# A change to a kernel

A Trainium2 kernel in raw Bass. Each change is traced through the code before it is run; then its result is given, and at the end why.

## The inputs

From the reference program:

~~~python
D_MODEL = 1024
BATCH = 1
SEQ = 512
DEPTH = 1
ATTN_HEADS = 8
HEAD_DIM = 64
ATTN_WIDTH = ATTN_HEADS * HEAD_DIM
MOBA_BLOCK = 256
MOBA_TOPK = 3
MOBA_QCHUNK = 128
REL_BUCKETS = 32
REL_MAX_DISTANCE = 2048
GMLP_WIDTH = D_MODEL // 2
GMLP_GROUPS = 8
GMLP_GROUP_DIM = GMLP_WIDTH // GMLP_GROUPS
GMLP_CHUNK = 128
PEER_HEADS = 8
PEER_NKEYS = 128
PEER_EXPERTS = PEER_NKEYS * PEER_NKEYS
PEER_QDIM = 128
PEER_HALF = PEER_QDIM // 2
PEER_TOPK = 16
PEER_TOKCHUNK = 128
IN_WIDTH = 3 * ATTN_WIDTH + 2 * GMLP_WIDTH + 2 * D_MODEL
NORM_EPS = 1e-6
NEG_INF = -1e30
kernel_name = "hybrid_moba_gmlp_peer_block"
_drawn_inputs = setup_inputs
def setup_inputs(seed: int = 0) -> dict:
    key = jax.random.key(seed)
    ks = jax.random.split(key, 24)
    f32 = jnp.float32
    L = DEPTH
    def nrm(k, shape, scale):
        return jax.random.normal(k, shape, f32) * scale
    return {
        "x": nrm(ks[0], (BATCH, SEQ, D_MODEL), 1.0),
        "c": nrm(ks[1], (BATCH, D_MODEL), 1.0),
        "ada_w": nrm(ks[2], (L, D_MODEL, 6 * D_MODEL), 0.5 * D_MODEL ** -0.5),
        "ada_b": nrm(ks[3], (L, 6 * D_MODEL), 0.02),
        "pre_g1": 1.0 + nrm(ks[4], (L, D_MODEL), 0.02),
        "post_g1": 1.0 + nrm(ks[5], (L, D_MODEL), 0.02),
        "w_in": nrm(ks[6], (L, D_MODEL, IN_WIDTH), D_MODEL ** -0.5),
        "gmlp_ln_g": 1.0 + nrm(ks[7], (L, GMLP_WIDTH), 0.02),
        "gmlp_ln_b": nrm(ks[8], (L, GMLP_WIDTH), 0.02),
        "gmlp_w_s": nrm(ks[9], (L, GMLP_GROUPS, GMLP_CHUNK, GMLP_CHUNK), GMLP_CHUNK ** -0.5),
        "gmlp_b_s": 1.0 + nrm(ks[10], (L, GMLP_GROUPS, GMLP_CHUNK), 0.02),
        "rel_bias": nrm(ks[11], (REL_BUCKETS, ATTN_HEADS), 0.5),
        "w_branch_attn": nrm(ks[12], (L, ATTN_WIDTH, D_MODEL), ATTN_WIDTH ** -0.5),
        "w_branch_gmlp": nrm(ks[13], (L, GMLP_WIDTH, D_MODEL), GMLP_WIDTH ** -0.5),
        "w_out": nrm(ks[14], (L, D_MODEL, D_MODEL), D_MODEL ** -0.5),
        "pre_g2": 1.0 + nrm(ks[15], (L, D_MODEL), 0.02),
        "post_g2": 1.0 + nrm(ks[16], (L, D_MODEL), 0.02),
        "peer_w_query": nrm(ks[17], (L, D_MODEL, PEER_HEADS * PEER_QDIM), D_MODEL ** -0.5),
        "peer_sub_keys": nrm(ks[18], (L, 2, PEER_NKEYS, PEER_HALF), PEER_HALF ** -0.5),
        "peer_u": nrm(ks[19], (L, PEER_EXPERTS, D_MODEL), D_MODEL ** -0.5),
        "peer_v": nrm(ks[20], (L, PEER_EXPERTS, D_MODEL), D_MODEL ** -0.5),
    }
def setup_inputs(seed=0):
    import zlib
    import numpy as np
    out = dict(_drawn_inputs(seed))
    spreads = {}
    factors = {'gmlp_ln_g': 3.466, 'gmlp_ln_b': 3.648, 'gmlp_b_s': 2.87, 'post_g2': 8.0}
    for name, (base, spread) in spreads.items():
        noise = np.random.default_rng([zlib.crc32(name.encode()), seed]).standard_normal(out[name].shape)
        drawn = base * np.exp(spread * noise) if base else spread * noise
        out[name] = jnp.asarray(drawn.astype(out[name].dtype))
    for name, factor in factors.items():
        out[name] = (out[name] * factor).astype(out[name].dtype)
    return out
~~~

## The kernel

This version passes the check below. Parts that the changes do not touch are left out, as marked.

~~~python
from contextlib import ExitStack
import math
import numpy as np
import concourse.bass as bass
from concourse import mybir
P = 128
D = 1024
S = 512
NT = S // P
KD = D // P
HALF = 512
H, DH = 8, 64
# ... lines 13 to 16 left out
PH, NK, QD = 8, 128, 128
TOPK = 16
# ... lines 19 to 23 left out
U32 = mybir.dt.uint32
# ... lines 25 to 32 left out
SLOT = {block: (n + 1) % 2 for n, block in enumerate(BLOCKS[:N_IN])}
# ... lines 34 to 53 left out
GRP, XGRP = 4, 2
EXTRA = (1, 3)
PART = 3
ROWS = GRP + XGRP
DT = NT - 1
EX = P // 2
DS = DT * P - EX
STEP = 4
N_STEP = NK // STEP
RUN, AHEAD_AT = 16, 9
N_RUN = NK // RUN
BEGUN = 2
BEGUN_WITH = {61 + 2 * n: (n // 4, n % 4) for n in range(8)}
def is_ahead(c):
    return c % RUN == AHEAD_AT
def computed(n, c):
    runs, rest = divmod(c, RUN)
    return n * (RUN - 1) + (runs * (RUN - 1) + rest - (rest > AHEAD_AT))
def begun_early(n, c):
    return isinstance(n, int) and n == 0 and c < BEGUN
def split(n, c):
    return computed(n, c) - BEGUN
def turn(n, c):
    return n * (RUN // STEP) + (c // STEP + 1)
def u_turn(n, c):
    runs, rest = divmod(c, RUN)
    fewer = int(rest % STEP == AHEAD_AT % STEP)
    return n * (RUN // STEP - fewer) + (runs * (RUN // STEP - fewer) + rest // STEP + 1 - fewer * (rest > AHEAD_AT))
# ... lines 82 to 87 stand in the diff
    n = np.arange(2 * S) - (P - 1)
    exact = BUCKETS // 2
    nf = np.maximum(n, exact).astype(np.float32)
    large = exact + (np.log(nf / np.float32(exact)) / np.float32(math.log(MAX_DIST / exact))
                     * np.float32(BUCKETS - exact)).astype(np.int32)
    b = np.where(n < exact, n, np.minimum(large, BUCKETS - 1))
    hot = (np.arange(BUCKETS)[:, None] == b[None, :]) & (n >= 0)[None, :]
    return np.concatenate([hot, (n < 0)[None, :]]).astype(np.float32)
def beside(m):
    return fillers(4 + 3 * m, 7 + 3 * m)
def heads_of_bank(t):
    return 2 if t == 0 else 4
def in_order(h, i):
    return 8 * (h // 2) + 2 * i + h % 2 + 1
LATE_COLS = [("col", 1), ("col", 3)]
def begun(pairs):
    return [job for p in pairs if jobs_of(p)[1] for job in jobs_of(p)[0]]
JOBS, PLACES, _used = {}, {}, [0] * 8
def place(jobs, some):
    for n, job in enumerate(jobs):
        JOBS.setdefault(job, len(JOBS))
        b = some[n % len(some)]
        PLACES[job] = (b, _used[b])
        _used[b] += 1
# ... lines 112 to 136 left out
_rest = [("mT", t, f) for t in range(2) for f in range(2)] + [("y", 0, f) for f in range(2)] \
    + [("mT", t, f) for t in range(2, NT) for f in range(2)] + [("y", 1, f) for f in range(2)] \
    + [("h2T", 0, f) for f in range(2)] + [("pq", 0, 0), ("pq", 0, 1), ("sc", 0, 0), ("pq", 0, 2), ("sc", 0, 1)] \
    + [("pq", 0, 3), ("sc", 0, 2)] + [("h2T", 1, f) for f in range(2)] + [("sc", 0, 3)] \
    + [("pq", 1, f) for f in range(2)] + [("sc", 1, q) for q in range(4)] \
    + [("y", t, f) for t in range(2, NT) for f in range(2)] \
    + [("kT", 0)] + [("h2T", 2, f) for f in range(2)] + [("pq", 2, f) for f in range(2)] + [("h2T", 3, f) for f in range(2)]
place(_rest, HIGH + LOW)
BESIDE = [("sc", 2, q) for q in range(4)] + [("pq", 3, f) for f in range(2)] \
    + [("sc", 3, q) for q in range(4)] + [("kT", t) for t in range(1, DT)]
# ... lines 147 to 155 left out
def build(nc, x, c, ada_w, ada_b, rows_g, w_in, ln_gb, w_s, b_s, rel, w_branch, w_out, w_query, keys,
  u_exp, u_by_key, v_exp, hot, ident_in, anti_in, out):
    bias_dram = nc.dram_tensor("bias_scratch", [H, 2 * S], F32, kind="Internal").ap()
    ctx = ExitStack()
    with ctx:
# ... lines 161 to 192 left out
        kT = at("kT", 143.5, [P, NT, S])
# ... lines 194 to 198 left out
        ya_raw, yg_raw = kT, zu
# ... lines 200 to 211 left out
        h2T = at("h2T", 119.5, [P, KD, S])
# ... lines 213 to 215 left out
        top_i = at("top_i", 172, [P, 2 * PH, TOPK], U32)
# ... lines 217 to 229 left out
        def places_of(t):
            m = early if t == 0 else late
            return m[:, 0:384].bitcast(U32).rearrange("p (n h k) -> p n h k", n=3, h=PH), \
                m[:, 1024:1280].rearrange("p (n k) -> p n k", n=2 * PH)
        def digits_of(t):
            m = early if t == 0 else late
            words = m[:, 0:1024].bitcast(U32).rearrange("p (n k) -> p n k", n=4)
# ... lines 237 to 239 left out
        h2_hi = at("h2_hi", split_at, [P, KD, DS], F32R)
        h2_lo = at("h2_lo", split_at + 10, [P, KD, DS], F32R)
        picksT = at("picksT", 178.5, [P, 3, DS])
        h2x = at("h2x", 203.5, [P, D])
        idx_by = at("idx_by", 182.25, [P, NK // GRP, ROWS], U32)
# ... lines 245 to 251 left out
        hot2 = [at(f"hot2_{r}", kb, [P, 4, P]) for r, kb in enumerate((24, 26, 171.5, 32))]
# ... lines 253 to 257 left out
        w_row = at("w_row", 131.5, [P, STEP, DS])
# ... lines 259 to 262 left out
        gel = at("gel", 169.5, [P, 2, DS])
        gated = at("gated", 172.5, [P, 2, DS])
        g_both = at("g_both", 177, [P, 2, DS, 2], F32R)
# ... lines 266 to 269 left out
        a_out = [at(f"a_out{s}", 28 + 1.25 * s, [P, DS]) for s in range(3)]
        a_early = at("a_early", 32.5, [P, DS])
        h2T_kept = at("h2T_kept", 0, [P, KD, DS])
        gel_begun = [at(f"gel_begun{c}", 12 + 1.25 * c, [P, DS]) for c in range(BEGUN)]
# ... lines 274 to 279 left out
        idx_u, idx_v = tiny[:, 0:ROWS].bitcast(U32), tiny[:, ROWS:2 * ROWS].bitcast(U32)
# ... lines 281 to 317 left out
        def stored(eng, *jobs):
            for b, n in last_of(jobs).items():
                eng.wait_ge(bank_free[b], n)
        def multiplied(eng, *jobs):
            for b, n in last_of(jobs).items():
                eng.wait_ge(bank_full[b], n)
        def group(kind):
            return [j for j in JOBS if j[0] == kind]
# ... lines 326 to 343 left out
        merged, x_new, h2_ready, idx_ready = (sem(n) for n in ("merged", "x_new", "h2_ready", "idx_ready"))
        wq_in, expd_ready, h2_hi_done, h2_lo_done, picks_ready, hot1_act, hot2_pool, hots_dve, apart_done = (
            sem(n) for n in ("wq_in", "expd_ready", "h2_hi_done", "h2_lo_done", "picks_ready", "hot1_act",
# ... lines 347 to 359 left out
        h2x_in, ex_ready, ex_in, ex_placed = (sem(n) for n in ("h2x_in", "ex_ready", "ex_in", "ex_placed"))
# ... lines 361 to 372 left out
        DS_GROUPS = P // 4
        ALL_GROUPS = DS // 4
        v_rows_by = v_exp.rearrange("(i b) d -> b i d", b=NK)
        class Blocks:
            def __init__(self, array, axis):
                self.array, self.axis = array, axis
            def __getitem__(self, b):
                at_b = slice(b, b + 1) if isinstance(b, int) else bass.ds(b, 1)
# ... lines 381 to 385 left out
        a_dram = nc.dram_tensor("a_scratch", [N_RUN, P, DS], F32, kind="Internal").ap()
# ... lines 387 to 389 left out
        def pair_done(eng, p):
            jobs, _, last = jobs_of(p)
            if last:
                multiplied(eng, jobs[-1])
# ... lines 394 to 412 left out
        def _(sp):
# ... lines 414 to 463 left out
            multiplied(sp, *group("pv"))
            for t in range(NT):
                sp.dma_start(xr[:, t, :], x[0, t * P:(t + 1) * P, :]).then_inc(x_in[t], 16)
            multiplied(sp, *group("ba"), *group("bg"))
# ... lines 468 to 484 left out
            def load_gates(q, b):
                sp.dma_start(w_row[:, q, 0:DS - EX].rearrange("p (t n) -> p t n", t=SPLIT), w_rows[b]).then_inc(w_row_in[q], 16)
            def store_gates(t):
                sp.wait_ge(w_staged, DS_GROUPS * (t + 1))
# ... lines 489 to 502 left out
            sp.dma_start(h2T_kept, h2T[:, :, 0:DS]).then_inc(x_saved, 16)
            sp.wait_ge(scores_read, NT)
            for half in range(2):
                sp.dma_start(h2x[half * EX:(half + 1) * EX], h2[SPLIT][EX:P]).then_inc(h2x_in, 16)
            sp.wait_ge(picks_ready, SPLIT + 1)
            sp.wait_ge(ex_ready, 1)
            for half in range(2):
                rows, cut = slice(half * EX, (half + 1) * EX), slice(half * EX, (half + 1) * EX)
                sp.dma_start(ex_picks[rows, 0], starts[EX:P, cut]).then_inc(ex_in, 16)
                sp.dma_start(ex_picks[rows, 1], picks[SPLIT][EX:P, 2, cut]).then_inc(ex_in, 16)
# ... lines 513 to 517 left out
            sp.wait_ge(w_staged, DS_GROUPS * 2)
# ... lines 519 to 535 left out
            with sp.Fori(0, N_RUN - 1) as n:
# ... lines 537 to 552 left out
        def _(pool):
# ... lines 554 to 566 left out
            stored(pool, ("ext", 0), ("ext", 1))
            pool.dma_start(bias_dram, ext).then_inc(bias_out, 16)
            pool.wait_ge(bias_out, 16)
            multiplied(pool, *group("xT"))
# ... lines 571 to 581 left out
            multiplied(pool, *group("ba"))
# ... lines 583 to 585 left out
            pool.memset(one, 1.0).then_inc(pool_const, 1)
            link(pool.iota(lane_i, pattern=[[1, P]], base=0, channel_multiplier=0))
            pool.tensor_copy(lane, lane_i).then_inc(pool_const, 1)
            for k, t in NORMS[2 * NT:3 * NT]:
                norm(k, t)
            def gather(n, part, table, rows, ix, ix_set, landed):
                slots = slice(part * PART, (part + 1) * PART)
                at_n = slice(n, n + 1) if isinstance(n, int) else bass.ds(n, 1)
                pool.tensor_copy(ix[:, slots], idx_by[:, at_n, slots].rearrange("p o s -> p (o s)")).then_inc(ix_set[part], 1)
                pool.wait_ge(ix_set[part], n + 1)
                pool.nop().then_inc(pool_passed, 1)
                for s in range(part * PART, (part + 1) * PART):
                    pool.indirect_dma_start(out=rows[s], out_offset=None, in_=table,
                                            in_offset=bass.IndirectOffsetOnAxis(ap=ix[:, s:s + 1], axis=0))\
                        .then_inc(landed[part], 16)
            def gather_u(n, part):
                gather(n, part, u_exp, u_rows, idx_u, idx_u_set, u_rows_in)
            def gather_v(n, part):
                gather(n, part, v_exp, v_rows, idx_v, idx_v_set, v_rows_in)
            def gate_rows(n, g, to, token, some):
                slots = 2 if len(some) == 4 else 4
                if not isinstance(g, int) or g >= 2:
                    pool.wait_ge(w_full, g - (slots - 1))
                    pool.nop().then_inc(pool_passed, 1)
# ... lines 610 to 616 stand in the diff
                    pool.wait_ge(picks_copied, n + (1 - EARLY))
                    pool.nop().then_inc(pool_passed, 1)
                    four = four_picks
                for j in some:
                    ins = pool.tensor_scalar(to[:, j], lane, four[:, 0, j:j + 1], four[:, 1, j:j + 1],
                                             ALU.is_equal, ALU.mult)
                ins.then_inc(hot2_pool, 1)
            pool.wait_ge(pool_const, 2)
            stored(pool, ("kT", 0))
# ... lines 626 to 636 stand in the diff
            for part in range(2):
                gather_u(0, part)
            pool.wait_ge(x_saved, 16 * NT)
            pool.wait_ge(a_early_full, N_RUN)
            pool.wait_ge(a_full, BEGUN)
            gather_v(0, 0)
            pool.wait_ge(gated_done, BEGUN)
            gather_v(0, 1)
            def next_rows(n):
                for part in range(2):
                    pool.wait_ge(u_rows_used[part], n + 1)
                    pool.nop().then_inc(pool_passed, 1)
                    gather_u(n + 1, part)
                for part in range(2):
                    pool.wait_ge(v_rows_used[part], n + 1)
                    pool.nop().then_inc(pool_passed, 1)
                    gather_v(n + 1, part)
            with pool.Fori(0, N_STEP - 1) as n:
                next_rows(n)
            pool.wait_ge(y_squared, 1)
            link(pool.tensor_scalar(y_sq[:, 2 * DT:2 * DT + 1], y_sq[:, 2 * DT:2 * DT + 1], 1.0, D * EPS,
                                    ALU.mult, ALU.add))
            pool.tensor_tensor(y_rstd[:, DT:DT + 1], y_sq[:, 2 * DT:2 * DT + 1], mhalf, ALU.pow).then_inc(y_normed, 1)
            for t in range(DT):
# ... lines 661 to 665 left out
        def _(pe):
# ... lines 667 to 704 left out
            def pair(p, some=range(4)):
# ... lines 706 to 708 left out
                hi, lo = w_hi[hi_slot(p)], ring_lo[:, SLOT[block], 2 * q:2 * q + 2]
# ... lines 710 to 718 left out
                for j, job in enumerate(jobs):
# ... lines 720 to 723 left out
                    for c in range(2):
                        high, low = rows[c]
                        if block[0] == "in" and block[1] < 2:
                            terms = [(hi[:, c, cut], high), (hi[:, c, cut], low), (lo[:, c, cut], high)]
                        else:
                            terms = [(high[:, cut], hi[:, c]), (high[:, cut], lo[:, c]), (low[:, cut], hi[:, c])]
# ... lines 730 to 736 left out
            def logits(m, some):
                for i in some:
                    w = P * (i + 1)
                    o = [start("s", 2 * m + e, i) for e in range(2)]
                    for e in range(2):
                        rows = slice(DH * e, DH * e + DH)
                        full(pe.matmul(o[e][:, 0:w], qT[rows, m, i * P:(i + 1) * P], kT[rows, m, 0:w],
# ... lines 744 to 770 left out
            stored(pe, *[("in", b, j) for b in range(3) for j in range(4)])
# ... lines 772 to 782 left out
            def values(m):
                stored(pe, *[("pT", 2 * m + e, i) for e in range(2) for i in range(NT)])
# ... lines 785 to 820 left out
            def mixer_out(t):
                stored(pe, ("mT", t, 0), ("mT", t, 1))
# ... lines 823 to 831 left out
            stored(pe, ("mT", 1, 0), ("mT", 1, 1))
# ... lines 833 to 836 left out
            def h2_across(t):
                pe.wait_ge(h2_ready, t + 1)
                for f in range(2):
                    transposes(("h2T", t, f), [h2[t][:, (4 * f + k) * P:(4 * f + k + 1) * P] for k in range(4)])
            def query(t, n):
                f, j = divmod(n, heads_of_bank(t))
                o = start("pq", t, f) if j == 0 else bank("pq", t, f)
                for k in range(KD):
                    last = pe.matmul(o[:, j * P:(j + 1) * P], wq[:, n // 4, k, n % 4 * P:(n % 4 + 1) * P],
                                     h2T[:, k, t * P:(t + 1) * P], start=(k == 0), stop=(k == KD - 1))
                if j == heads_of_bank(t) - 1:
                    full(last, "pq", t, f)
            def match_keys(t, some=range(4)):
                for f in sorted({2 * q // heads_of_bank(t) for q in some}):
                    stored(pe, ("pq", t, f))
# ... lines 852 to 857 left out
            def picks_across(t):
                pe.wait_ge(picks_ready, t + 1)
                transposes(("kT", t), [picks[t][:, a, :] for a in range(3)])
            def across(t):
                h2_across(t)
                stored(pe, ("h2T", t, 0), ("h2T", t, 1))
            h2_across(0)
            mixer_part(1, 1, range(2, KD))
            stored(pe, ("h2T", 0, 0), ("h2T", 0, 1))
# ... lines 867 to 874 left out
            stored(pe, ("h2T", 1, 0), ("h2T", 1, 1))
# ... lines 876 to 880 left out
            picks_across(0)
# ... lines 882 to 885 left out
            stored(pe, *[j for j in JOBS if j not in BESIDE and JOBS[j] >= JOBS["h2T", 3, 1] - 7])
            def spread(g, place, ones, gates):
                if isinstance(g, int):
# ... lines 889 to 891 left out
                    pe.wait_ge(w_staged, g - 1)
                for j in range(4):
                    last = pe.matmul(banks[6 + place % 2][:, j * P:(j + 1) * P], ones[:, j], gates[:, j],
                                     start=True, stop=True)
                last.then_inc(w_full, 1)
            def first_ahead(k, part):
                o = banks[4 + k % 2][:, 0:DS]
                if part == 0:
                    pe.wait_ge(*early_landed(k))
                    if k >= 2:
                        pe.wait_ge(a_copied, k - 1)
                for d in (2 * part, 2 * part + 1):
                    last = pe.matmul(o, u_early[k % 4][:, d], h2T[:, d, 0:DS], start=(d == 0), stop=(d == KD - 1))
                if part == 3:
                    last.then_inc(a_early_full, 1)
            for g in range(EARLY):
                pe.wait_ge(hot1_act, g + 1)
                pe.wait_ge(hot2_pool, g + 1)
                spread(g, g, first_hot1[g % 2], first_hot2[g % 2])
                if g < len(WITH_GROUP):
                    step, t, n = WITH_GROUP[g]
                    if step == "query":
                        query(t, n)
                    else:
# ... lines 916 to 925 stand in the diff
                    pe.wait_ge(x_saved, 16 * (NT + 1))
                    pe.wait_ge(u_raw_in[c], 16)
                    pe.wait_ge(a_copied, N_RUN)
                for d in (2 * part, 2 * part + 1):
                    last = pe.matmul(o, u_raw[:, c, d], h2T_kept[:, d], start=(d == 0), stop=(d == KD - 1))
                if part == 3:
                    last.then_inc(a_full, 1)
            def four_groups(m):
                for q in range(4):
                    pe.wait_ge(hots_dve, m * 4 + (q - (EARLY - 1)))
                    if q % 2 == 1:
                        pe.wait_ge(hot2_pool, m * 2 + (EARLY // 2 + q // 2 + 1))
                    if q == 3:
                        pe.wait_ge(hot1_act, m + (EARLY - EARLY // 4 + 1))
                    spread(m * 4 + q, q, hot1[q], hot2[q])
# ... lines 941 to 947 stand in the diff
            def first(n, c):
                if is_ahead(c):
                    return
                j, r = n * RUN + c, c % 2
                pe.wait_ge(u_lo_done, split(n, c + 1))
                if not isinstance(j, int) or j >= 2:
                    pe.wait_ge(gel_done, j - 1)
                o = banks[6 + r][:, 0:DS]
                for k in range(KD):
                    pe.matmul(o, u_hi[:, r, k], h2_hi[:, k], start=(k == 0), stop=False)
                    pe.matmul(o, u_hi[:, r, k], h2_lo[:, k], start=False, stop=False)
                    last = pe.matmul(o, u_lo[:, r, k], h2_hi[:, k], start=False, stop=(k == KD - 1))
                last.then_inc(a_full, 1)
            def second(n, c):
                j, r = n * RUN + c, c % 2
                pe.wait_ge(v_lo_done, j + 1)
                pe.wait_ge(g_lo_done, j + 1)
                is_first, is_last = (isinstance(j, int) and j == n for n in (0, NK - 1))
                both = g_both[:, r, DS - EX:DS].rearrange("p t a -> p (t a)")
                for f in range(2):
                    o, half = banks[2 * (DT - 1) + f][:, :], slice(f * HALF, (f + 1) * HALF)
                    pe.matmul(o, both, v_hi[:, r, half], start=is_first, stop=False)
                    last = pe.matmul(o, both, v_lo[:, r, half], start=False, stop=is_last)
                if is_last:
                    last.then_inc(y_full, 1)
                for t in range(DT - 1):
                    hi, lo = (g_both[:, r, t * P:(t + 1) * P, a] for a in range(2))
                    for f in range(2):
                        o, half = banks[2 * t + f][:, :], slice(f * HALF, (f + 1) * HALF)
                        pe.matmul(o, hi, v_hi[:, r, half], start=is_first, stop=False)
                        pe.matmul(o, hi, v_lo[:, r, half], start=False, stop=False)
                        last = pe.matmul(o, lo, v_hi[:, r, half], start=False, stop=is_last)
# ... lines 980 to 983 left out
            pe.wait_ge(w_staged, ALL_GROUPS)
            pe.wait_ge(h2_lo_done, 1)
# ... lines 986 to 990 left out
            with pe.Fori(1, N_RUN - 1) as n:
# ... lines 992 to 1007 left out
        def _(act):
# ... lines 1009 to 1021 left out
            for f in range(2):
                o = take(act, "ext", f)
                act.activation(ext[:, f * HALF:(f + 1) * HALF], o[0:H, :], ACT.Copy).then_inc(free("ext", f), 1)
            for t in range(NT):
                act.wait_ge(rstd_ready, t + 1)
                act.activation(nat[:, t, :], xr[:, t, :], ACT.Copy, scale=rstd(0, t)).then_inc(xn_ready, 1)
            for t in range(NT):
                for f in range(2):
                    o = take(act, "xT", t, f)
                    act.activation(quads(xnT, t, f), four(o), ACT.Copy).then_inc(free("xT", t, f), 1)
            def high(p):
# ... lines 1033 to 1036 left out
                act.activation(w_hi[hi_slot(p)], ring[:, SLOT[block], 2 * q:2 * q + 2], ACT.Copy).then_inc(w_hi_done, 1)
            def rows_high(q):
                act.wait_ge(h_scaled, q + 1)
                act.activation(hT_hi[:, 2 * q:2 * q + 2], xnT[:, 2 * q:2 * q + 2], ACT.Copy).then_inc(h_hi_done, 1)
            def out_of_banks(b):
                for j in range(4):
                    o = take(act, "in", b, j)
                    done = free("in", b, j)
                    if b == 0:
                        act.activation(qT[:, j, :], o[:, :], ACT.Copy, scale=DH ** -0.5).then_inc(done, 1)
                    elif b < 3:
                        act.activation((kT, va)[b - 1][:, j, :], o[:, :], ACT.Copy).then_inc(done, 1)
# ... lines 1049 to 1086 left out
            multiplied(act, *group("gT"))
            for t in range(NT):
                act.activation(yg_raw[:, :, t * P:(t + 1) * P], four(bank("gT", t)), ACT.Copy)\
                    .then_inc(free("gT", t), 1)
            def probs_across(h):
                if h >= 2:
                    multiplied(act, ("pv", h - 2))
                for i in range(NT):
                    o = take(act, "pT", h, i)
                    w = P * (i + 1)
                    act.activation(pT[:, h % 2, 0:i + 1, i * P:(i + 1) * P],
                                   o[:, 0:w].rearrange("p (j q) -> p j q", j=i + 1), ACT.Copy)\
                        .then_inc(free("pT", h, i), 1)
            for m in range(H // 2):
# ... lines 1101 to 1111 left out
                for h in (2 * m, 2 * m + 1):
                    rows = slice(DH * (h % 2), DH * (h % 2) + DH)
                    o = take(act, "pv", h)
                    act.activation(ya_raw[rows, m, :], o[rows, :], ACT.Copy).then_inc(free("pv", h), 1)
# ... lines 1116 to 1118 left out
                stored(act, ("pv", 2 * m), ("pv", 2 * m + 1))
                act.activation(ya_hi[:, m], ya_raw[:, m], ACT.Copy).then_inc(ya_hi_done, 1)
# ... lines 1121 to 1123 left out
                if m < 2:
                    half = slice(2 * m, 2 * m + 2)
                    stored(act, *group("gT"))
                    act.activation(yg_hi[:, half], yg_raw[:, half], ACT.Copy).then_inc(yg_hi_done, 1)
            for p in range(38, 44):
                high(p)
            def merged_across(t):
                for f in range(2):
                    o = take(act, "mT", t, f)
                    act.activation(quads(mT, t, f), four(o), ACT.Copy, scale=0.5).then_inc(free("mT", t, f), 1)
            multiplied(act, ("pv", H - 1))
            merged_across(0)
            merged_across(1)
            def mixer_half(t, f):
                o = take(act, "y", t, f)
                act.activation(nat[:, t, f * HALF:(f + 1) * HALF], o[:, :], ACT.Copy).then_inc(free("y", t, f), 1)
            def mixer_out(t):
                mixer_half(t, 0)
                mixer_half(t, 1)
                stored(act, ("y", t, 0), ("y", t, 1))
# ... lines 1144 to 1155 left out
            multiplied(act, *group("ba"), *group("bg"))
# ... lines 1157 to 1162 left out
            def h2_across(t):
                for f in range(2):
                    o = take(act, "h2T", t, f)
                    act.activation(quads(h2T, t, f), four(o), ACT.Copy).then_inc(free("h2T", t, f), 1)
            def query(t, f):
                if t and f == 0:
                    multiplied(act, *[("sc", t - 1, q) for q in range(4)])
                o, w = take(act, "pq", t, f), heads_of_bank(t)
                act.activation(pqT[:, w * f:w * f + w, :], o[:, 0:w * P].rearrange("p (k t) -> p k t", k=w), ACT.Copy)\
                    .then_inc(free("pq", t, f), 1)
            def match_keys(t, some=range(4)):
# ... lines 1174 to 1177 left out
                for q in some:
                    o = take(act, "sc", t, q)
                    act.activation(scores[:, t % 2, 2 * q:2 * q + 2, :], o[:, :].rearrange("p (e k) -> p e k", e=2),
                                   ACT.Copy).then_inc(free("sc", t, q), 1)
            def picks_across(t):
                o = take(act, "kT", t)
                n = min(P, DS - t * P)
                act.activation(picksT[:, :, t * P:t * P + n],
                               o[:, 0:3 * P].rearrange("p (a t) -> p a t", a=3)[:, :, 0:n], ACT.Copy)\
                    .then_inc(free("kT", t), 1)
            h2_across(0)
            mixer_half(1, 1)
            stored(act, ("y", 1, 0), ("y", 1, 1))
# ... lines 1191 to 1209 left out
            picks_across(0)
# ... lines 1211 to 1213 left out
            def stage(g, r, t, at_token):
                act.wait_ge(w_full, g + 1)
                o = banks[6 + r][:, :].rearrange("p (t b) -> p b t", t=4)
                tokens = slice(at_token, at_token + 4) if isinstance(at_token, int) else bass.ds(at_token, 4)
                act.activation(staged[t][:, :, tokens], o, ACT.Copy).then_inc(w_staged, 1)
            def late_hots(m, t):
                n = m + (EARLY - EARLY // 4 + t * DS_GROUPS // 4 + 1)
# ... lines 1221 to 1226 left out
            def stages(t, lo, hi):
                with act.Fori(lo, hi) as m:
                    for r in range(4):
                        stage(m * 4 + (t * DS_GROUPS + r), r % 2, t, m * 16 + 4 * r)
# ... lines 1231 to 1244 left out
            act.wait_ge(h2_ready, NT)
            act.wait_ge(sq_ready, sq[0])
            multiplied(act, *group("y"))
            act.wait_ge(pool_const, 2)
            stored(act, ("kT", 0))
            first_hots(0)
            first_hots(1)
            query(2, 1)
            h2_across(3)
            for g in range(EARLY):
                stage(g, g % 2, 0, 4 * g)
                if g in AHEAD_OUT:
                    k = AHEAD_OUT[g]
                    act.wait_ge(a_early_full, k + 1)
                    if k >= 3:
                        act.wait_ge(a_saved, 16 * (k - 2))
                    act.activation(a_out[k % 3], banks[4 + k % 2][:, 0:DS], ACT.Copy).then_inc(a_copied, 1)
                if g + 2 < EARLY:
                    first_hots(g + 2)
                step, t, n = WITH_GROUP[g] if g < len(WITH_GROUP) else (None, 0, 0)
                if step == "query" and n in (3, 7):
                    query(t, n // 4)
                elif step == "match":
# ... lines 1268 to 1286 stand in the diff
                if is_ahead(c):
                    return
                j, q, r = n * RUN + c, c % STEP, c % 2
                act.wait_ge(u_raw_in[q], 16 * u_turn(n, c))
                if not isinstance(j, int) or j > BEGUN:
                    act.wait_ge(a_full, computed(n, c - 1))
                act.activation(u_hi[:, r], u_raw[:, q], ACT.Copy).then_inc(u_hi_done, 1)
            def gelu_begun(c):
                act.wait_ge(a_full, c + 1)
                act.activation(gel_begun[c], banks[4 + c][:, 0:DS], ACT.Gelu_apprx_tanh).then_inc(gel_done, 1)
            stages(2, 0, 2)
            act.wait_ge(w_upper_stored, 16)
            u_high(0, BEGUN)
            stages(2, 2, 3)
            gelu_begun(0)
            stages(2, 3, (ALL_GROUPS - 2 * DS_GROUPS) // 4)
            def v_high(n, c):
                j, q, r = n * RUN + c, c % STEP, c % 2
                act.wait_ge(v_raw_in[q], 16 * turn(n, c))
                if not isinstance(j, int) or j >= 2:
                    act.wait_ge(v_done, j - 1)
                act.activation(v_hi[:, r], v_raw[:, q], ACT.Copy).then_inc(v_hi_done, 1)
            def half_gates(n, c):
                j, q = n * RUN + c, c % STEP
                at_j = slice(j, j + 1) if isinstance(j, int) else bass.ds(j, 1)
                act.activation(w_row[:, q, DS - EX:DS], staged[SPLIT][:, at_j].rearrange("p o t -> p (o t)"), ACT.Copy)
            def block_step(n, c):
                b, r = n * RUN + c, c % 2
                if not begun_early(n, c):
# ... lines 1316 to 1319 left out
                    if not isinstance(b, int) or b >= 2:
                        act.wait_ge(gated_done, b - 1)
                    act.activation(gel[:, r], a_early if is_ahead(c) else banks[6 + r][:, 0:DS], ACT.Gelu_apprx_tanh)\
                        .then_inc(gel_done, 1)
                if not isinstance(b, int) or 0 < b and b + 2 < NK:
                    u_high(n, c + 2)
                act.wait_ge(gated_done, b + 1)
                if not isinstance(b, int) or b >= 2:
                    act.wait_ge(v_done, b - 1)
                act.activation(g_both[:, r, :, 0], gated[:, r], ACT.Copy).then_inc(g_hi_done, 1)
                if not isinstance(b, int) or b + 1 < NK:
# ... lines 1331 to 1336 left out
            act.wait_ge(w_staged, ALL_GROUPS)
# ... lines 1338 to 1340 left out
            def run(n):
                for c in range(RUN):
                    block_step(n, c)
                    first_rows = isinstance(n, int) and n == 0 and c < STEP
# ... lines 1345 to 1347 left out
            with act.Fori(1, N_RUN - 1) as n:
# ... lines 1349 to 1354 left out
            for f in range(2):
                act.activation(y_parts[:, f * HALF:(f + 1) * HALF], banks[2 * (DT - 1) + f][:, :], ACT.Copy)\
# ... lines 1357 to 1367 left out
        def _(dve):
# ... lines 1369 to 1382 left out
            stored(dve, ("colT",))
# ... lines 1384 to 1387 left out
            def with_gain(row):
                n, one, by = {2: (0, 0.0, ALU.add), 4: (1, 1.0, ALU.add), 5: (2, math.sqrt(D), ALU.mult)}[row]
                stored(dve, ("ada", 2 * row), ("ada", 2 * row + 1))
                dve.wait_ge(gains_in, 16)
                dve.scalar_tensor_tensor(mod(row), mod(row), one, gains[:, n], by, ALU.mult).then_inc(mods_ready, 1)
            def chunks(b):
                n = ADA_ORDER.index(b)
                s = sums[:, n % 2]
                if n >= 2:
                    a = ADA_ORDER[n - 2]
                    multiplied(dve, ("col", a) if a < ADA_COLS else ("ada", a))
# ... lines 1399 to 1420 left out
            def rows_low(q):
# ... lines 1422 to 1424 left out
                dve.tensor_tensor(hT_lo[:, two], xnT[:, two], hT_hi[:, two].bitcast(F32), ALU.subtract)\
                    .then_inc(h_lo_done, 1)
            def low(p):
# ... lines 1428 to 1430 left out
                dve.tensor_tensor(ring_lo[:, SLOT[block], two], ring[:, SLOT[block], two],
                                  w_hi[hi_slot(p)].bitcast(F32), ALU.subtract).then_inc(w_lo_done, 1)
            def zv_spread(t):
                stored(dve, ("in", 4, t))
                link(dve.bn_stats(bn(t), zv[:, t, :]))
                dve.bn_aggr(mv(t), bn(t)).then_inc(v_var, 1)
            def zv_normed(t):
                dve.wait_ge(v_rs, t + 1)
                link(dve.tensor_scalar(zv[:, t, :], zv[:, t, :], mv(t)[:, 0:1], v_rstd(t), ALU.subtract, ALU.mult))
# ... lines 1440 to 1445 left out
            stored(dve, *group("xT"))
# ... lines 1447 to 1487 left out
            stored(dve, *[("in", 3, t) for t in range(NT)])
# ... lines 1489 to 1498 left out
            def biased(m, some=range(NT)):
                if m and 0 in some:
                    multiplied(dve, *[("pT", 2 * m - 2 + e, i) for e in range(2) for i in range(NT)])
# ... lines 1502 to 1521 left out
            for m in range(H // 2):
# ... lines 1523 to 1530 left out
                dve.tensor_tensor(ya_lo[:, m], ya_raw[:, m], ya_hi[:, m].bitcast(F32), ALU.subtract).then_inc(ya_lo_done, 1)
# ... lines 1532 to 1534 left out
                if m < 2:
                    half = slice(2 * m, 2 * m + 2)
                    dve.wait_ge(yg_hi_done, m + 1)
                    dve.tensor_tensor(yg_lo[:, half], yg_raw[:, half], yg_hi[:, half].bitcast(F32), ALU.subtract)\
                        .then_inc(yg_lo_done, 1)
            stored(dve, *group("in"))
# ... lines 1541 to 1546 left out
            def merge(f):
                cut = slice(f * HALF, (f + 1) * HALF)
                for t in range(NT):
# ... lines 1550 to 1552 left out
                    stored(dve, ("ba", t, f), ("bg", t, f))
# ... lines 1554 to 1579 left out
            def settled():
                dve.wait_ge(dve_tick, ticks[0])
            def pick(t):
                side = [scores[:, t % 2, n // 2, (n % 2) * NK:(n % 2 + 1) * NK] for n in range(2 * PH)]
                place, top_f = places_of(t)
                for some in ([range(4 * q, 4 * q + 4) for q in range(4)] if t == 0 else [range(2 * PH)]):
                    stored(dve, *[("sc", t, q) for q in range(some[0] // 4, some[-1] // 4 + 1)])
# ... lines 1587 to 1589 left out
                    settled()
# ... lines 1591 to 1598 left out
                    settled()
# ... lines 1600 to 1606 left out
                    settled()
                for i0, i1, nj in ((0, CORNER, TOPK), (CORNER, TOPK, CORNER)):
                    lo, n = (0, CORNER * TOPK) if i0 == 0 else (CORNER * TOPK, CANDS - CORNER * TOPK)
                    shape = [P, PH, i1 - i0, nj]
                    by_side = top.rearrange("p (h a) k -> p h a k", a=2)
                    ins = dve.tensor_tensor(
                        cands[:, :, lo:lo + n].rearrange("p h (i j) -> p h i j", j=nj),
# ... lines 1614 to 1621 left out
                settled()
# ... lines 1623 to 1627 left out
                settled()
# ... lines 1629 to 1632 left out
                settled()
# ... lines 1634 to 1636 left out
                settled()
                if t >= 2:
                    dve.wait_ge(expd_ready, t - 1)
                tick(dve.tensor_tensor(shifted[:, t % 2].rearrange("p (h k) -> p h k", h=PH), best,
                                       best[:, :, 0:1].to_broadcast([P, PH, TOPK]), ALU.subtract))
# ... lines 1642 to 1644 left out
                settled()
# ... lines 1646 to 1649 left out
                settled()
# ... lines 1651 to 1654 left out
                settled()
                tick(dve.tensor_scalar(first, i_of, float(CORNER), float(CORNER * (TOPK - CORNER)),
                                       ALU.mult, ALU.add))
                settled()
                tick(dve.scalar_tensor_tensor(first, i_of, float(TOPK), first, ALU.mult, ALU.min))
                settled()
                tick(dve.tensor_tensor(j_of, place[:, 0], first, ALU.subtract))
                settled()
                for n in range(4):
                    tick(dve.tensor_scalar(ones_of[n], as_number, 3 - n, 1, ALU.logical_shift_right, ALU.bitwise_and))
                settled()
                wide, halves = [P, PH, TOPK, TOPK // 2], halves_of(t)
                for half in range(2):
# ... lines 1668 to 1671 left out
                    settled()
                    tick(dve.copy_predicated(to, at_half.rearrange("p (n k) -> p n k", n=PH).unsqueeze(3).to_broadcast(wide),
                                             top_f[:, sides, TOPK // 2:TOPK].unsqueeze(2).to_broadcast(wide)))
                settled()
                for n, width in ((1, 4), (2, 2), (3, 1)):
                    where = ones_of[n].rearrange("p (a k) -> p a k", a=2).unsqueeze(3).to_broadcast([P, 2, P, width])
                    tick(dve.copy_predicated(halves[:, :, :, 0:width], where, halves[:, :, :, width:2 * width]))
                    settled()
# ... lines 1680 to 1684 left out
                settled()
            def divide(t):
                dve.wait_ge(expd_ready, t + 1)
                heads = expd[t].rearrange("p (h k) -> p h k", h=PH)
                tick(dve.tensor_reduce(esum, heads, AX, ALU.add))
                settled()
                tick(dve.reciprocal(einv, esum))
                settled()
                dve.tensor_tensor(picks[t][:, 2, :].rearrange("p (h k) -> p h k", h=PH), heads,
                                  einv.unsqueeze(2).to_broadcast([P, PH, TOPK]), ALU.mult).then_inc(picks_ready, 1)
            x_step(0)
            multiplied(dve, *group("mT"))
            h2_step(0)
            x_step(1)
            dve.wait_ge(h2_ready, 1)
            pick(0)
            divide(0)
            multiplied(dve, *[("h2T", t, f) for t in range(2) for f in range(2)])
            pick(1)
            pick(2)
            divide(1)
            pick(3)
            divide(2)
            tick(dve.scalar_tensor_tensor(starts.bitcast(U32), picks[SPLIT][:, 0, :], float(NK), picks[SPLIT][:, 1, :],
# ... lines 1709 to 1727 stand in the diff
                    return
                q, r = c % STEP, c % 2
                dve.wait_ge(u_hi_done, split(n, c + 1))
                dve.tensor_tensor(u_lo[:, r], u_raw[:, q], u_hi[:, r].bitcast(F32), ALU.subtract)\
                    .then_inc(u_lo_done, 1)
            def four_groups(m):
                for r in range(4):
                    dve.wait_ge(w_full, m * 4 + (r - 3))
                    if r < 3:
                        dve.tensor_tensor(hot1[r], lane.unsqueeze(1).to_broadcast([P, 4, P]),
                                          picksT[:, 0, bass.ds(m * 16 + 4 * r, 4)].unsqueeze(2).to_broadcast([P, 4, P]),
                                          ALU.is_equal)
                    for j in range(4 - POOL_ROWS[r]):
                        token = bass.ds(m * 16 + (4 * r + j), 1)
# ... lines 1742 to 1748 stand in the diff
                four_groups(m)
            divide(3)
            dve.wait_ge(a_saved, 16 * N_RUN)
            dve.wait_ge(hot1_act, EARLY + (ALL_GROUPS - EARLY) // 4)
            link(dve.memset(acc0, 0.0))
            dve.wait_ge(picks_ready, NT)
            for to, of in mine:
                ins = dve.tensor_copy(gate_by[:, :, to], by_four[2][:, :, of])
            ins.then_inc(ex_placed, 1)
            dve.tensor_copy(gate_by[:, :, 1:4:2], by_two[1]).then_inc(ex_placed, 1)
            def v_low(n, c):
                j, q, r = n * RUN + c, c % STEP, c % 2
                dve.wait_ge(v_hi_done, j + 1)
                dve.tensor_tensor(v_lo[:, r], v_raw[:, q], v_hi[:, r].bitcast(F32), ALU.subtract)\
                    .then_inc(v_lo_done, 1)
            def block_step(n, c):
                b, q, r = n * RUN + c, c % STEP, c % 2
                dve.wait_ge(gel_done, BEGUN if begun_early(n, c) else b + 1)
                dve.wait_ge(w_row_in[q], 16 * turn(n, c))
                dve.tensor_tensor(gated[:, r], gel_begun[c] if begun_early(n, c) else gel[:, r], w_row[:, q], ALU.mult)\
                    .then_inc(gated_done, 1)
                if not isinstance(b, int) or 0 < b and b + 2 < NK:
                    u_low(n, c + 2)
                dve.wait_ge(g_hi_done, b + 1)
                dve.tensor_tensor(g_both[:, r, :, 1], gated[:, r], g_both[:, r, :, 0].bitcast(F32), ALU.subtract)\
                    .then_inc(g_lo_done, 1)
            def next_values(n, c):
                b = n * RUN + c
                if not isinstance(b, int) or b + 1 < NK:
                    v_low(n, c + 1)
            def own(n, q):
# ... lines 1780 to 1789 left out
                after_first = not isinstance(n, int) or n > 0
                if q == 2:
# ... lines 1792 to 1794 left out
                    at_n = slice(n, n + 1) if isinstance(n, int) else bass.ds(n, 1)
# ... lines 1796 to 1816 left out
            dve.wait_ge(h2x_in, 32)
            dve.wait_ge(ex_placed, 2)
            dve.wait_ge(w_full, ALL_GROUPS)
# ... lines 1820 to 1841 left out
            with dve.Fori(1, N_RUN - 1) as n:
# ... lines 1843 to 1886 left out
~~~

## The check

Each version is built for the chip and then run in the instruction-level simulator with its race detector on. The run must end, and the outputs must be finite and agree with the reference within bounds. A version can fail by a data race, a semaphore race, a deadlock, NaN or inf, wrong values, a read of memory that it has not written, or a refusal by the build. The simulator fills memory that was never written with NaN and refuses most reads of bytes that still belong to an earlier tile.

## Change 1, to the kernel above

~~~diff
--- before.py
+++ after.py
@@ -82,6 +82,7 @@
 CORNER = 4
 CANDS = CORNER * TOPK + (TOPK - CORNER) * CORNER
 EARLY = 28
+PICKS_WITH = 24
 OWN, SPLIT = NT - 1, NT - 2
 POOL_ROWS = (0, 2, 0, 1)
 def bucket_onehot():
@@ -610,7 +611,7 @@
                 if not isinstance(n, int) or n:
                     pool.wait_ge(hot2_pool, n)
                     pool.nop().then_inc(pool_passed, 1)
-                if isinstance(token, int):
+                if isinstance(n, int) and n < EARLY:
                     four = picksT[:, 1:3, token:token + 4]
                 else:
                     pool.tensor_copy(four_picks, picksT[:, 1:3, bass.ds(token, 4)]).then_inc(picks_copied, 1)
@@ -626,11 +627,15 @@
             pool.wait_ge(h2_ready, NT)
             for g in range(EARLY):
                 gate_rows(g, g, first_hot2[g % 2], 4 * g, range(4))
-            stored(pool, ("kT", 1), ("kT", 2))
-            with pool.Fori(EARLY // 4, ALL_GROUPS // 4) as m:
-                for n in range(2):
-                    gate_rows(m * 2 + (EARLY // 2 + n), m * 4 + (2 * n + 1), hot2[2 * n + 1], m * 16 + (8 * n + 4),
-                              range(4 - POOL_ROWS[2 * n + 1], 4))
+            stored(pool, ("kT", 1))
+            def late_rows(lo, hi):
+                with pool.Fori(lo, hi) as m:
+                    for n in range(2):
+                        gate_rows(m * 2 + (EARLY // 2 + n), m * 4 + (2 * n + 1), hot2[2 * n + 1], m * 16 + (8 * n + 4),
+                                  range(4 - POOL_ROWS[2 * n + 1], 4))
+            late_rows(EARLY // 4, DS_GROUPS // 4)
+            stored(pool, ("kT", 2))
+            late_rows(DS_GROUPS // 4, ALL_GROUPS // 4)
             multiplied(pool, *group("h2T"))
             pool.wait_ge(idx_ready, 1)
             pool.wait_ge(w_stored[1], 16)
@@ -916,10 +921,10 @@
                         match_keys(t)
                 for k, part in AHEAD_WITH.get(g, []):
                     first_ahead(k, part)
+                if g == PICKS_WITH:
+                    picks_across(1)
             pe.wait_ge(w_staged, EARLY)
-            picks_across(1)
-            picks_across(2)
-            stored(pe, ("kT", 1), ("kT", 2))
+            stored(pe, ("kT", 1))
             def first_begun(c, part):
                 o = banks[4 + c][:, 0:DS]
                 if part == 0:
@@ -941,7 +946,11 @@
                     if isinstance(m, int) and m * 4 + q in BEGUN_WITH:
                         first_begun(*BEGUN_WITH[m * 4 + q])
             alone = min(BEGUN_WITH) // 4
-            with pe.Fori(EARLY // 4, alone) as m:
+            with pe.Fori(EARLY // 4, DS_GROUPS // 4) as m:
+                four_groups(m)
+            picks_across(2)
+            stored(pe, ("kT", 2))
+            with pe.Fori(DS_GROUPS // 4, alone) as m:
                 four_groups(m)
             for m in range(alone, ALL_GROUPS // 4):
                 four_groups(m)
@@ -1268,19 +1277,21 @@
                     match_keys(t)
                 if g == 14:
                     gates_exp(1)
-                if g == 26:
+                if g == 22:
                     gates_exp(2)
-            act.wait_ge(h2x_in, 32)
-            act.activation(h2_hi, h2T[:, :, 0:DS], ACT.Copy).then_inc(h2_hi_done, 1)
+                if g == PICKS_WITH:
+                    picks_across(1)
+                if g == EARLY - 3:
+                    act.wait_ge(h2x_in, 32)
+                    act.activation(h2_hi, h2T[:, :, 0:DS], ACT.Copy).then_inc(h2_hi_done, 1)
             gates_exp(3)
-            picks_across(1)
-            picks_across(2)
             act.wait_ge(a_saved, 16 * N_RUN)
             stages(0, EARLY // 4, DS_GROUPS // 4)
+            picks_across(2)
             act.wait_ge(h2_lo_done, 1)
             act.wait_ge(x_saved, 16 * (NT + 1))
             act.wait_ge(ex_in, 64)
-            multiplied(act, ("kT", 1), *group("pq"))
+            multiplied(act, ("kT", 2), *group("pq"))
             stages(1, 0, DS_GROUPS // 4)
             act.wait_ge(w_stored[0], 16)
             def u_high(n, c):
@@ -1709,19 +1720,14 @@
                                           ALU.mult, ALU.add))
             settled()
             dve.nop().then_inc(ex_ready, 1)
-            dve.wait_ge(h2_hi_done, 1)
-            dve.tensor_tensor(h2_lo, h2T[:, :, 0:DS], h2_hi.bitcast(F32), ALU.subtract).then_inc(h2_lo_done, 1)
             by_four = [picks[OWN][:, a].rearrange("p (n s) -> p n s", s=GRP) for a in range(3)]
             mine = (slice(0, 3, 2), slice(0, 2)), (slice(4, 6), slice(2, 4))
             for to, of in mine:
                 ins = dve.scalar_tensor_tensor(idx_by[:, :, to], by_four[0][:, :, of], float(NK), by_four[1][:, :, of],
                                                ALU.mult, ALU.add)
             tick(ins)
-            settled()
-            dve.wait_ge(ex_in, 64)
             by_two = [ex_picks[:, a].rearrange("p (n s) -> p n s", s=XGRP) for a in range(2)]
-            dve.tensor_copy(idx_by[:, :, 1:4:2], by_two[0].bitcast(U32)).then_inc(idx_ready, 1)
-            stored(dve, ("kT", 1), ("kT", 2))
+            stored(dve, ("kT", 0), ("kT", 1))
             dve.wait_ge(pool_const, 2)
             def u_low(n, c):
                 if is_ahead(c):
@@ -1742,7 +1748,15 @@
                         ins = dve.tensor_scalar(hot2[r][:, j], lane, picksT[:, 1, token], picksT[:, 2, token],
                                                 ALU.is_equal, ALU.mult)
                     ins.then_inc(hots_dve, 1)
-            with dve.Fori(EARLY // 4, ALL_GROUPS // 4 - 1) as m:
+            with dve.Fori(EARLY // 4, DS_GROUPS // 4) as m:
+                four_groups(m)
+            dve.wait_ge(h2_hi_done, 1)
+            dve.tensor_tensor(h2_lo, h2T[:, :, 0:DS], h2_hi.bitcast(F32), ALU.subtract).then_inc(h2_lo_done, 1)
+            settled()
+            dve.wait_ge(ex_in, 64)
+            dve.tensor_copy(idx_by[:, :, 1:4:2], by_two[0].bitcast(U32)).then_inc(idx_ready, 1)
+            stored(dve, ("kT", 2))
+            with dve.Fori(DS_GROUPS // 4, ALL_GROUPS // 4 - 1) as m:
                 four_groups(m)
             u_low(0, BEGUN)
             with dve.Fori(ALL_GROUPS // 4 - 1, ALL_GROUPS // 4) as m:
~~~

### Trace

1. The hunks in order:
 - Constant `PICKS_WITH = 24`.
 - `gate_rows`: the direct slice of `picksT` now needs `n < EARLY`.
 - Pool: late loop split at `DS_GROUPS // 4`, with `kT` 1 waited before it and `kT` 2 in the middle.
 - PE: `picks_across(1)` goes into group 24. Of the `kT` jobs, the end of the early loop waits only for `kT` 1.
 - PE: late loop split, with `picks_across(2)` between the halves.
 - ACT: `gates_exp(2)` at g 22, `picks_across(1)` at 24, `h2_hi` at 25, `picks_across(2)` after `stages(0, ...)`; the `multiplied` wait names `kT` 2.
 - DVE: `h2_lo`, the `ex_in` wait and the second `idx_by` copy move behind the first late trip. `kT` 0 and 1 are waited first, `kT` 2 later.

2. Loop ranges. `DS_GROUPS` = 32, `DT` = 3, `DS` = 384 - 64 = 320, `ALL_GROUPS` = 80. The first late loop is `Fori(7, 8)`: one trip, m = 7, groups 28 to 31, tokens 112 to 127. The second starts at m = 8 and token 128. PE's second loop is `Fori(8, 15)`, since `min(BEGUN_WITH) // 4` = 61 // 4 = 15, and m 15 to 19 are unrolled. DVE runs 7, then 8 to 18, then 19. Pool runs 7, then 8 to 19. All 13 late trips are covered once on each engine.

3. Which picks does each trip read? m = 7 reads columns 112 to 127, all from `kT` 0. m = 8 to 15 reads 128 to 255, from `kT` 1; m = 16 to 19 reads 256 to 319, from `kT` 2. DVE has `stored(dve, ("kT", 0), ("kT", 1))` before m = 7 and `stored(dve, ("kT", 2))` before m = 8. Pool waited `kT` 0 before its early loop, then 1, then 2. ACT writes `picksT` itself, and its completions are counted on the bank semaphores. No trip reads columns before their writer is waited for.

4. Could a one-trip `Fori` hand out a plain integer? If so, `token` is an integer at m = 7, and the old test would take the slice and skip `picks_copied`. With the new test n = 7*2 + 14 = 28 and then 29, neither below 28, so the copy runs and increments. The waits are n + (1 - 28) = 1 and 2. At m = 8, n = 30 and the wait is 3, which matches three copies. With a register both paths agree as well. `bass.ds` with an integer start occurs already in DVE's `Fori(19, 20)` trip, and an integer m in PE's unrolled trips.

5. Pool slot reuse. At m = 7, g = 29: `w_full` >= 26 and `hot2_pool` >= 28. At m = 8, g = 33: `w_full` >= 30, so group 29 has read `hot2[1]`. At m = 19, g = 77 waits 74, so group 73 is done. `four_picks` is rewritten only after `hot2_pool` reached n, that is, after its last reader. DVE at m = 8 waits `w_full` 29, 30, 31, 32 for r = 0 to 3, each the completion of that slot's previous group.

6. Counts on PE. m = 7 waits `hots_dve` 28 + q - 27 = 1 to 4, `hot2_pool` 29 for q = 1 and 30 for q = 3, and `hot1_act` 7 + 22 = 29. DVE yields 4, Pool 2. `late_hots` gives the same 29 as its n; its body is left out. m = 8 waits `hots_dve` 5, given after DVE has seen `kT` 2.

7. Can group 24 hang? PE waits `picks_ready` >= 2, given by `divide(1)`, which follows `pick(2)` and needs `expd_ready` 2 from ACT's `gates_exp(1)` at g = 14. `pick(2)` needs the `sc` 2 jobs, from a `match` in `WITH_GROUP`. That list is not printed; in passing code ACT reaches `gates_exp(2)` only after such matches. `gates_exp(2)` at g 22 needs `pick(2)`'s subtraction, whose wait is `expd_ready` 1. No edge points back to group 22 or later, unless the hidden list puts a match there.

8. Bank order. `kT` 1 comes after `sc` 3 and before `kT` 2 in `BESIDE`. ACT and PE keep that order if the `sc` 3 match lies before group 24. Eight queries and two matches fill about ten groups, though the table is unseen. `spread` uses banks 6 and 7, and `first_ahead` banks 4 and 5; the banks of `BESIDE` are left out. Each transpose goes through the same `start` and `take` counts wherever it is issued.

9. ACT's `h2x_in` >= 32 at g = 25. SP issues those loads after `scores_read` >= 4, which depends on `pick(3)`, on `sc` 3 and, at most, on `gates_exp(1)`. PE's groups 26 and 27 wait on ACT, but nothing printed on SP before the loads waits on them. SP's lines 489 to 502 are left out. If they waited for an `a_out` copied after group 25 there would be a cycle; `AHEAD_OUT` is unseen as well. The question stays open, with no printed line making it a fault.

10. `h2_hi` bytes. The write at `split_at` now precedes groups 26 and 27. Its wait for `h2x_in` still orders it behind the DMA reads of `h2[SPLIT]`, and PE's transposes of h2 are complete because ACT took every `h2T` bank before the loop. It reads only `h2T`, stored by ACT, with `stored(pe, ...)` and the drained banks before it. `split_at` itself is unseen.

11. Chain at the middle. DVE m = 7 → PE m = 7 → ACT `stages(0, 7, 8)` → `picks_across(2)`. PE issues the `kT` 2 transposes after group 31 with `picks_ready` >= 3, from `divide(2)`, which DVE issued before `starts`. ACT stores it, then waits `h2_lo_done`. DVE gives that after m = 7 with only `h2_hi_done` needed. Then `ex_in` 64 needs `picks_ready` 3 and `ex_ready`, both already given. Nothing in the chain waits on m = 8. ACT's `stages(1, ...)` meets PE's m = 8, which has DVE and Pool behind `kT` 2. The chain closes.

12. Removed ordering on DVE. `h2_hi_done` and `ex_in` used to come before the first late hots. Now `hot1`, `hot2[0]` and `hot2[2]` (171.5 to 173.5 KiB) are written first. `top_i` at 172 is DVE's own and lies behind `settled()`. `picksT` is 178.5 to 182.25 and `idx_by` 182.25 to 183, which do not meet them. `a_out` at 28 to 31.75 lies between `hot2[1]` and `hot2[3]`. `starts`, still being read by SP's DMA, has no printed address, nor have `hot1` and `u_early`. A conflict there is possible but cannot be shown.

13. `idx_by`: slots from `mine` end in `tick(ins)`, and `settled()` stands before the copy that increments `idx_ready`. The Trainium skill's VectorE page says that its drain does not make a same-engine result visible; this semaphore does cover it. Pool reads only after `idx_ready`.

14. `h2_lo` reads `h2T` later, while `w_row` at 131.5 KiB overlaps `h2T` (119.5 to 135.5). The printed loads of `w_row` stand behind SP's `w_staged` >= 64, and ACT reaches 64 only after `h2_lo_done`. `stages(1, ...)` now waits for `kT` 2 on PE, the last reader of `picks` through the array.

15. Weighing. Every printed count and range agrees, and the integer case is handled. The riskiest new accesses are the early `h2_hi` write, closed by `act.wait_ge(h2x_in, 32)`, and the m = 7 hots ahead of `ex_in`, whose neighbours are unseen. The remaining danger is a race over a hidden address or a hidden SP wait. The forecast is a pass with moderate confidence.

Verdict before the run: it passes the check (chance of passing: 64 in 100).

### Result

The version passed the check. It also gave the right result on a Trainium2 chip.

## Why change 1 passed

A near version deadlocked:

~~~text
DeadlockException: Deadlock detected!
simulate(): machine quiescent with 5 timeline(s) still parked — deadlock:
  Core 0: PL waits for an instruction of its own.
  The program has branches, so an instruction said to be still to come may never run.
  Core 0: PL is stuck at I-1141 (EventSemaphore, just before kernel.py:622): picks_copied (Sem189) is 1 and must be >= 3. PL I-1129 (TensorCopy, kernel.py:617) adds 1 on each pass of its loop, and PL is stuck in that loop at I-1141; 1 more instruction would add to it.
[cut]
~~~

From that version to this one:

~~~diff
--- before.py
+++ after.py
@@ -612,5 +612,5 @@
                     pool.wait_ge(hot2_pool, n)
                     pool.nop().then_inc(pool_passed, 1)
-                if isinstance(token, int):
+                if isinstance(n, int) and n < EARLY:
                     four = picksT[:, 1:3, token:token + 4]
                 else:
~~~

The likeliest place to break is Pool's new one-trip loop, `late_rows(EARLY // 4, DS_GROUPS // 4)`, that is `Fori(7, 8)`. There `n` is `m * 2 + (EARLY // 2 + n)`, so 28 and 29. The wait `picks_copied, n + (1 - EARLY)` asks for 1 and 2, and then for 3 at m = 8.

The near version differs only in `if isinstance(token, int):`. Its message says `picks_copied` is 1 and must be >= 3, stuck in the loop that holds the copy. A wait for 3 is m = 8, n = 30, so the copy made there is the only increment and the m = 7 trip made none. Hence that trip took the direct slice, which means the builder gave the one-trip loop an integer `m`. That is inferred from the counts. Pool then waits for its own later copies, and the other engines park.

`if isinstance(n, int) and n < EARLY:` sends 28 and 29 through the copy, so the value is 3 when 3 is asked. The early calls, n = 0 to 27, still slice directly and are not counted. The rule comes from the code: a wait whose value is computed from a trip number needs, on every trip it counts, the increments that the value assumes; here that is one for each `n`. The change passed in the simulator and, separately, gave the right result on the chip.

The trace in hindsight. The forecast was right. Step 4 decided it: it asked whether a one-trip `Fori` could hand out an integer, and counted 1, 2 and 3 correctly. Step 15 then named other accesses as the riskiest, though the near run shows the count was the sensitive place.

Step 14 is false in "The printed loads of `w_row` stand behind SP's `w_staged` >= 64": only the definition of `load_gates` is printed, ahead of that wait, and its calls are left out. Step 12's list of early writes is incomplete: `range(4 - POOL_ROWS[r])` makes DVE write two rows of `hot2[1]` and three of `hot2[3]` at m = 7 as well, and `hot2[3]` (32 to 34 KiB) shares bytes with `a_early` at 32.5, which the step does not weigh.

Steps 7 and 8 guessed at `WITH_GROUP`, and step 8 also at the banks. Steps 9, 10 and 12 rested on left-out SP lines or addresses. The pass shows that no deadlock from steps 7 to 9 and no race from steps 10 or 12 arose in this run; it does not show which hidden line prevents them.

To carry over. When a loop is split so that one part has a single trip, check every `isinstance(..., int)` branch inside it with an integer index, and recount the semaphore that only one of the branches increments.
